# A change to a kernel

A Trainium2 kernel in Tile. Each change is traced through the code before it is run; then its result is given, and at the end why.

## The inputs

From the reference program:

~~~python
D_MODEL = 1024
BATCH = 1
SEQ = 1024
DEPTH = 2
N_MIXERS = 4
N_PER_MIXER = tuple((DEPTH - m + N_MIXERS - 1) // N_MIXERS for m in range(N_MIXERS))
PLE_DIM = 256
ROPE_THETA = 10000.0
EPS = 1e-6
Q_BLOCK = 128
D_FF = (-((-8 * D_MODEL) // 3) + 255) // 256 * 256
GLA_HEADS = 4
GLA_DK = D_MODEL // 2
GLA_DV = D_MODEL
GLA_HK = GLA_DK // GLA_HEADS
GLA_HV = GLA_DV // GLA_HEADS
GLA_RANK = 16
GLA_TAU = 16.0
GLA_CHUNK = 64
GLA_IN = 2 * GLA_DK + 2 * GLA_DV + 2 * GLA_RANK
DIFF_HEAD_DIM = 64
DIFF_HEADS = D_MODEL // (2 * DIFF_HEAD_DIM)
DIFF_IN = 3 * D_MODEL
SSD_D_INNER = 2 * D_MODEL
SSD_HEAD_DIM = 64
SSD_HEADS = SSD_D_INNER // SSD_HEAD_DIM
SSD_GROUPS = 8
SSD_STATE = 128
SSD_CONV = 5
SSD_CHUNK = 128
SSD_CONV_DIM = SSD_D_INNER + 2 * SSD_GROUPS * SSD_STATE
SSD_IN = SSD_D_INNER + SSD_CONV_DIM + 2 * SSD_HEADS
DIL_PAIRS = ((128, 1), (512, 4), (2048, 16))
DIL_GROUPS = len(DIL_PAIRS)
DIL_HEADS = 16
DIL_HEAD_DIM = 64
DIL_IN = 3 * DIL_GROUPS * DIL_WIDTH
~~~

The reference program's inputs, by name, type and shape:

~~~text
x: float32 [1, 1024, 1024]
p: float32 [2, 1, 1024, 256]
norm_mix: float32 [2, 1024]
norm_ffn: float32 [2, 1024]
ffn_w_in: float32 [2, 1024, 5632]
ffn_w_out: float32 [2, 2816, 1024]
ple_norm: float32 [2, 1024]
ple_w_gate: float32 [2, 1024, 1024]
ple_w_proj: float32 [2, 256, 1024]
gla_w_in: float32 [1, 1024, 3104]
gla_w_gate_f: float32 [1, 16, 512]
gla_b_gate_f: float32 [1, 512]
gla_w_gate_b: float32 [1, 16, 512]
gla_b_gate_b: float32 [1, 512]
gla_g_out: float32 [1, 256]
gla_w_out: float32 [1, 1024, 1024]
diff_w_in: float32 [1, 1024, 3072]
diff_g_q: float32 [1, 2, 64]
diff_g_k: float32 [1, 2, 64]
diff_lam_q1: float32 [1, 64]
diff_lam_k1: float32 [1, 64]
diff_lam_q2: float32 [1, 64]
diff_lam_k2: float32 [1, 64]
diff_g_sub: float32 [1, 128]
diff_w_out: float32 [1, 1024, 1024]
ssd_w_in: float32 [0, 1024, 6208]
ssd_conv_w: float32 [0, 5, 4096]
ssd_conv_b: float32 [0, 4096]
ssd_dt_bias_f: float32 [0, 32]
ssd_a_log_f: float32 [0, 32]
ssd_dt_bias_b: float32 [0, 32]
ssd_a_log_b: float32 [0, 32]
ssd_d: float32 [0, 32]
ssd_g_norm: float32 [0, 2048]
ssd_w_out: float32 [0, 2048, 1024]
dil_w_in: float32 [0, 1024, 9216]
dil_g_q: float32 [0, 3, 64]
dil_g_k: float32 [0, 3, 64]
dil_w_out: float32 [0, 1024, 1024]
~~~

## The kernel

This version passes the check below. Parts that the changes do not touch are left out, as marked.

~~~python
import itertools
import math
from contextlib import ExitStack
import concourse.bass as bass
import concourse.tile as tile
from concourse import mybir
from concourse._compat import with_exitstack
F32 = mybir.dt.float32
F32R = mybir.dt.float32r
U32 = mybir.dt.uint32
AF = mybir.ActivationFunctionType
ALU = mybir.AluOpType
AX = mybir.AxisListType
PSUM = bass.MemoryType.PSUM
DRAM = bass.MemoryType.DRAM
P = 128
S = 1024
D = 1024
KT = D // P
NT = S // P
DFF = 2816
NJ = DFF // P
NG = NJ // 2
EPS = 1e-6
GH = 4
GDV = 256
# ... lines 27 to 34 left out
ALL = slice(None)
# ... lines 36 to 41 left out
def f32(ap):
    return ap.bitcast(F32)
def sl(i, n=P):
    return slice(i * n, (i + 1) * n)
def both(pair, *idx):
    return pair[0][idx], pair[1][idx]
# ... lines 48 to 58 left out
):
# ... lines 60 to 62 left out
    const = ctx.enter_context(tc.tile_pool(name="const", bufs=1))
    praw = ctx.enter_context(tc.tile_pool(name="praw", bufs=4))
    pw = ctx.enter_context(tc.tile_pool(name="pw", bufs=6))
    ph = ctx.enter_context(tc.tile_pool(name="ph", bufs=8))
# ... lines 67 to 69 left out
    dram = ctx.enter_context(tc.tile_pool(name="dram", bufs=1, space=DRAM))
# ... lines 71 to 75 left out
    const.tile([P, 24], F32, name="pad0")
# ... lines 77 to 82 left out
    def ptA(name):
        return psA.tile([P, 2, 512], F32, tag="A", name=name)
    def ptB(name):
        return psB.tile([P, 512], F32, tag="B", name=name)
    def ht(name, shape=None):
        return ph.tile([P] + (shape or [D]), F32, tag="h", name=name)
    def rawt(name, shape=None):
        return praw.tile([P] + (shape or [D]), F32, tag="raw", name=name)
    def open_pool(name, side="left"):
        return tc.alloc_tile_pool(name=name, bufs=1, side=side, reuse_waits="tile")
    def hi_lo(src, hi, lo, lo_eng=None):
        nc.scalar.copy(hi, src)
        (lo_eng or nc.vector).tensor_tensor(lo, src, f32(hi), ALU.subtract)
    def load_w(src, shape, name, pair=None, lo_eng=None):
        raw = rawt(name + "_raw", shape)
        nc.sync.dma_start(raw, src)
        pair = pair or tuple(pw.tile([P] + shape, F32R, tag="w", name=f"{name}{i}") for i in range(2))
# ... lines 100 to 105 left out
    def block_t(pool, name, bufs=2):
        return pool.tile([P, 4, D], F32R, tag="x", name=name, bufs=bufs)
    def load_wout(w, pools, bufs, name, engs, lead=1):
        wo, raw = [], {}
        for k in range(-1, KT):
# ... lines 111 to 113 left out
            if k >= 0:
                if k % 4 == 0:
                    blk = [block_t(pools[k // 4], f"{name}{k}{z}", bufs) for z in range(2)]
# ... lines 117 to 119 left out
    def mm3(ps, lhs, rhs, start, stop, **kw):
        (lh, ll), (rh, rl) = lhs, rhs
        nc.tensor.matmul(ps, lh, rl, start=start, stop=False, **kw)
        nc.tensor.matmul(ps, ll, rh, start=False, stop=False, **kw)
        nc.tensor.matmul(ps, lh, rh, start=False, stop=stop, **kw)
# ... lines 125 to 130 left out
        g = const.tile([P, D], F32, tag="grow", name=name)
# ... lines 132 to 150 left out
    def half_tiles(pool, half, name, bufs=2):
# ... lines 152 to 161 left out
    def run(gen):
        last = None
        for last in gen:
# ... lines 165 to 170 left out
    def gla(hx, hx_pool, gain):
        w_in, w_out = gla_w_in[0], gla_w_out[0]
# ... lines 173 to 175 left out
        ob = pool.tile([P, NT, GDV], F32, name="ob")
# ... lines 177 to 191 left out
            c = const.tile([P, D], F32, tag="grow", name="gc")
# ... lines 193 to 201 left out
        class W:
# ... lines 203 to 210 left out
            def split(self, i, eng=nc.gpsimd):
                raw = self.raw.pop(i)
                pools = [(self.pool, self.tag), (self.pool, self.tag) if self.kt == KT else (ph, "h")]
                pair = tuple(z.tile([P, self.nk, self.ncol], F32R, tag=tag, name=f"{self.name}_{i}{j}")
                             for j, (z, tag) in enumerate(pools))
                nc.scalar.copy(pair[0], raw)
                flat = [z.rearrange("p k c -> p (k c)") for z in (pair[1], raw, f32(pair[0]))]
                for c in range(2):
                    eng.tensor_tensor(*(z[:, sl(c, self.nk * self.ncol // 2)] for z in flat), ALU.subtract)
                self.pair[i] = pair
# ... lines 221 to 247 left out
        def ple_proj(w, nm):
            raw, done = {}, None
            def evac(t, ps):
                for n in range(2):
                    r = pool.tile([P, 512], F32, tag="r", name=f"{nm}o{t}{n}", bufs=2)
                    nc.scalar.copy(r, ps[:, n, :])
                    nc.sync.dma_start(pp_dram[0][sl(t), sl(n, 512)], r)
# ... lines 255 to 258 left out
            def split(t):
                pair = pool.tile([P, 2, 2, P], F32R, tag="v", name=f"{nm}h{t}", bufs=7)
                hi_lo(raw[t // 2][:, :, sl(t % 2)], pair[:, 0], pair[:, 1])
                return pair[:, 0], pair[:, 1]
# ... lines 263 to 334 left out
        st = {}
# ... lines 336 to 344 left out
        def gx(h, d, half):
            tmp = st["gt", h, d, half]
            nc.scalar.activation(tmp[:, 0, :], tmp[:, 0, :], AF.Exp, scale=-1.0)
        def gl(h, d):
            for half in range(2):
                tmp = st["gt", h, d, half]
                nc.scalar.activation(tmp[:, 0, :], tmp[:, 0, :], AF.Ln, bias=1.0)
        def gs(h, d, half, eng=nc.gpsimd):
            tmp = st["gt", h, d, half]
# ... lines 354 to 393 left out
        def lo(x):
            qk = st["qk", x]
            nc.vector.tensor_tensor(qk[1], st["ex", x], f32(qk[0]), ALU.subtract)
        def kup(x):
            st["kp", x] = ps = ptB("kups%d_%d_%d" % x)[:, :P]
            nc.tensor.transpose(ps, st["ex", x][:, 1, :], ident)
        def kuh(x):
            pair_t(x, "ku", [P], 2)
            nc.scalar.copy(st["ku", x][0], st["kp", x])
        def kul(x):
            ku = st["ku", x]
            nc.vector.tensor_tensor(ku[1], st.pop(("kp", x)), f32(ku[0]), ALU.subtract)
        def vvh(x):
            pair_t(x, "vv", [GDV], 2)
            nc.scalar.copy(st["vv", x][0], vt[x[0], x[2]])
        def vvl(x):
            vv = st["vv", x]
            nc.vector.tensor_tensor(vv[1], vt[x[0], x[2]], f32(vv[0]), ALU.subtract)
        def sp(x):
            qk = st["qk", x]
            st["sp", x] = ps = ptB("sps%d_%d_%d" % x)[:, :P]
            mm3(ps, both(qk, ALL, 1), both(qk, ALL, 0), True, True)
# ... lines 416 to 421 left out
        def ph_(x):
            if x[1] == 0:
                pair_t(x, "p", [P], 2)
                nc.scalar.copy(st["p", x][0], scores[:, x[2], :])
        def pl(x):
            if x[1] == 0:
                p_ = st["p", x]
                nc.vector.tensor_tensor(p_[1], scores[:, x[2], :], f32(p_[0]), ALU.subtract)
# ... lines 430 to 437 left out
        def up(x):
            if not is_last(x):
                st["up", x] = ps = ptB("ups%d_%d_%d" % x)[:, :GDV]
                mm3(ps, st["ku", x], st["vv", x], True, True)
        def w(x):
# ... lines 443 to 448 left out
            else:
                y = prev(x)
                nc.vector.scalar_tensor_tensor(w_, st["w", y], alpha(y), ps, ALU.mult, ALU.add)
# ... lines 452 to 455 left out
        def sl_(x):
            if not is_last(x):
                s = st["s", x]
                nc.vector.scalar_tensor_tensor(s[1], st["w", x], alpha(x), f32(s[0]), ALU.mult, ALU.subtract)
        def op(x):
# ... lines 461 to 463 left out
            st["o", x] = ps = ptB("ops%d_%d_%d" % x)[:, :GDV]
            if d == 0:
                mm3(ps, st["p", x], st["vv", x], True, is_first(x))
            if not is_first(x):
                mm3(ps, both(st["qk", x], ALL, 0), st["s", prev(x)], d == 1, True)
        def oev(x):
            if x[1] == 1 and not is_first(x):
                nc.scalar.copy(ob[:, x[2], :], st.pop(("o", x)))
        def oad(x):
            h, d, t = x
            if d == 0:
# ... lines 475 to 478 left out
                else:
                    nc.vector.tensor_tensor(o, ob[:, t, :], ps, ALU.add)
        def osq(x):
            h, d, t = x
            if d == 0:
                nc.scalar.activation(ob[:, t, :], st["oo", x], AF.Square, accum_out=rs[:, h, t:t + 1])
        def og(x):
            h, d, t = x
            if d == 0:
                o = st.pop(("oo", x))
                nc.gpsimd.tensor_tensor(o, o, gcon["gout"], ALU.mult)
                nc.sync.dma_start(o_dram[sl(t), sl(h, GDV)], o)
                c = slice(t, t + 1) if h == GH - 1 else ALL
                if t == NT - 1 or h == GH - 1:
                    nc.gpsimd.tensor_scalar(rs[:, h, c], rs[:, h, c], 1.0 / GDV, EPS, ALU.mult, ALU.add)
# ... lines 494 to 499 left out
        def load_z():
            wz["raw"] = raw = rawt("wz_raw", [KT, 32])
            nc.sync.dma_start(raw, w_cols(w_in, 0, KT, 3072, 32))
        def split_z():
            wz["pair"] = pair = tuple(pw.tile([P, KT, P], F32R, tag="w", name=f"wz{i}") for i in range(2))
            all_, high = (z.rearrange("p k (i c) -> p k i c", c=32) for z in pair)
            raw = wz.pop("raw")
            nc.scalar.copy(all_[:, :, 0:3, :], raw.unsqueeze(2).broadcast_to([P, KT, 3, 32]))
            nc.gpsimd.tensor_tensor(all_[:, :, 3, :], raw, f32(all_[:, :, 0, :]), ALU.subtract)
            nc.scalar.copy(high[:, :, 0:3, :], f32(all_[:, :, 0:3, :]))
            nc.vector.tensor_tensor(high[:, :, 3, :], raw, raw, ALU.subtract)
# ... lines 511 to 515 left out
        def LX(t):
            xs[t] = ht(f"x{t}")
# ... lines 518 to 520 left out
        def SQ(t):
            ss = tiny.tile([P, 1], F32, tag="ss", name=f"nx{t}ss")
            nc.scalar.activation(ptA(f"nx{t}sq").rearrange("p a b -> p (a b)"), xs[t], AF.Square, accum_out=ss)
            rst[t] = rstd_of(ss, 1, 1.0 / D, f"nx{t}r")
        def MU(t):
            nc.vector.scalar_tensor_tensor(xs[t], xs[t], rst.pop(t), xs["g"], ALU.mult, ALU.mult)
        def TR(t):
            transpose_t(xs.pop(t), *hx_t(hx, t), f"nx{t}")
        def VM(t):
            if t % 2:
                vps[t // 2] = ptB(f"v0ps{t}").rearrange("p (b f) -> p b f", f=GDV)
            ps = vps[t // 2]
            for k in range(KT):
                mm3(ps[:, t % 2, :], hx_kt(hx, k, t), wv.at(k), k == 0, k == KT - 1)
            if t % 2 == 0:
                v_out(0)(t, ps)
        def ZM(half):
            ps = ptB(f"z{half}")
            for k in range(KT):
                for w, xk in zip(wz["pair"], hx_k(hx, k, half)):
                    nc.tensor.matmul(ps, w[:, k], xk, start=k == 0 and w is wz["pair"][0], stop=k == KT - 1 and w is wz["pair"][1])
            nc.scalar.copy(zT[:, sl(half, 512)], ps)
            low = zT[32:64, sl(half, 512)]
            nc.vector.tensor_tensor(low, ps[32:64, :], f32(low), ALU.subtract)
        def QK(n, half):
            if n not in qkps:
                qkps[n] = ptA(f"{n}0ps")
            for k in range(KT):
                mm3(qkps[n][:, half, :], {"q": wq, "k": wk}[n].at(k), hx_k(hx, k, half), k == 0, k == KT - 1)
            if half == 0:
                t = ht(n + "0T", [2, 512])
                {"q": qT, "k": kT}[n][0] = t.rearrange("p a b -> p (a b)")
                nc.scalar.copy(t, qkps[n])
# ... lines 554 to 560 left out
        def pump(amount):
            nonlocal due
            due += amount
            while due > 0:
                c = next(filler, None)
                if c is None:
# ... lines 567 to 580 left out
        def gate_l(t):
            new = ht if t < 2 else rawt
# ... lines 583 to 585 left out
        def gate_c(t):
            o, r = go.pop(t)
            nc.scalar.activation(r, r, AF.Silu)
            for h in range(GH):
                nc.vector.scalar_tensor_tensor(o[:, h, :], o[:, h, :], rs[:, h, t:t + 1], r[:, h, :], ALU.mult, ALU.mult)
            return o.rearrange("p a b -> p (a b)")
        wgen = load_wout(w_out, (hx_pool, hx_pool), 4, "gwo", (nc.vector, nc.gpsimd, nc.vector, nc.vector), 4)
        tiles = out_tiles(hs, x, wo, gate_l, gate_c, "go")
        calls, tick, LO, LEAD = 0, 0, len(steps), 7
        def core_step(s):
            nonlocal calls, tick
            for name, off in order:
                i = s + off
                if name == "F":
# ... lines 600 to 604 left out
                    if s >= LO:
                        if (tick in (0, LEAD) or tick >= 2 * LEAD and calls == KT + 1) and len(done) < 5:
                            done.extend(t for t in (next(tiles),) if t is not None)
                        tick += 1
                elif name == "W":
# ... lines 610 to 612 left out
                elif name[0] == "g":
# ... lines 614 to 616 left out
                elif 0 <= i < len(steps):
                    core[name](steps[i])
        start_ops = {
            "LX": LX, "GL": GL, "SQ": SQ, "MU": MU, "TR": TR, "VM": VM, "ZM": ZM,
            "wvL": lambda i: wv.load((i,)), "wqL": wq.load, "wkL": wk.load, "zL": load_z, "wgL": load_gates, "CL": load_consts,
            "wvS": lambda i: wv.split(i), "wvV": lambda i: wv.split(i, nc.vector), "wqS": lambda: wq.split(0),
            "wkS": lambda: wk.split(0), "wqV": lambda: wq.split(0, nc.vector), "wkV": lambda: wk.split(0, nc.vector),
# ... lines 624 to 630 left out
        with tc.manual_schedule(engines={E.PE, E.DVE, E.Activation, E.Pool}):
            for token in START.split():
# ... lines 633 to 639 left out
    def out_tiles(hs, h_dram, wo, load, comp, nm):
        src, pair = {}, {}
        for i in range(NT + 2):
            if i == 0:
                load(0)
            if i + 1 < NT:
                load(i + 1)
            if i < NT:
                hs.append(ht(f"{nm}h{i}"))
                nc.sync.dma_start(hs[i], h_dram[sl(i), :])
            if 1 <= i <= NT:
                pair[i - 1] = tuple(pw.tile([P, KT, P], F32R, tag="w", name=f"{nm}t{i}{j}") for j in range(2))
                transpose_t(src.pop(i - 1), pair[i - 1][0], pair[i - 1][1], f"{nm}t{i - 1}")
            if i < NT:
                src[i] = comp(i)
            if i >= 2:
                t = i - 2
                if (t, -1) in mid:
                    mid[t, -1]()
                for n in range(2):
                    ps = ptA(f"{nm}{t}{n}")[:, 0, :]
                    for k in range(KT):
                        mm3(ps, both(pair[t], ALL, k), both(wo[k], ALL, sl(n, 512)), k == 0, k == KT - 1)
                        if k % 2:
                            yield None
                    nc.vector.tensor_tensor(hs[t][:, sl(n, 512)], hs[t][:, sl(n, 512)], ps, ALU.add)
                    if (t, n) in mid:
                        mid[t, n]()
            yield i - 2
# ... lines 669 to 675 stand in the diff
        lo_half, hi_half = sl(0, 512), sl(1, 512)
        st = {}
        def nsq(t):
            nc.sync.dma_start(h_mid[sl(t), :], hs[t])
            if dbg is not None:
                nc.sync.dma_start(dbg[3 * layer, sl(t), :], hs[t])
            junk = pw.tile([P, D], F32, tag="w", name=f"nf{layer}{t}sq")
            ss = tiny.tile([P, 1], F32, tag="ss", name=f"nf{layer}{t}ss")
            nc.scalar.activation(junk, hs[t], AF.Square, accum_out=ss)
            st["r", t] = rstd_of(ss, 1, 1.0 / D, f"nf{layer}{t}r")
            st["xn", t] = junk if t == NT - 1 else hs[t]
        def nmul(t):
            nc.vector.scalar_tensor_tensor(st["xn", t], hs[t], st.pop(("r", t)), g, ALU.mult, ALU.mult)
            hs[t] = st.pop(("xn", t))
        def turn(src, t, i):
            ps = ptB(f"nf{layer}{t}t{i}").rearrange("p (k t) -> p k t", t=P)
            for k in range(4):
                nc.tensor.transpose(ps[:, k, :], src[:, sl(k)], ident)
            return ps
        def put(p, src, t, lo_eng=None):
            c = t // 2
            hi_lo(src.rearrange("p (k t) -> p k t", t=P) if len(src.shape) == 2 else src,
                  T[p][:, :, sl(c)], T[p][:, :, sl(4 + c)], lo_eng)
        def flat(ps):
            return ps.rearrange("p k t -> p (k t)")
        def put_x(t):
            if t % 2 == 0:
                for i, p in enumerate((1, 2)):
                    ps = turn(hs[t][:, sl(i, 512)], t, i)
                    put(p, ps, t)
                    nc.scalar.copy(hs[t][:, sl(i, 512)], flat(ps))
                return
            e, o = hs[t - 1], hs[t]
            a, b = (turn(o[:, sl(i, 512)], t, i) for i in range(2))
            t2 = pw.tile([P, 512], F32, tag="w", name=f"nf{layer}{t}t2")
            nc.scalar.copy(o[:, hi_half], flat(b))
            nc.vector.tensor_tensor(e[:, lo_half], flat(a), e[:, lo_half], ALU.subtract)
            nc.vector.tensor_tensor(o[:, lo_half], o[:, hi_half], flat(a), ALU.subtract)
            nc.vector.tensor_tensor(t2, o[:, hi_half], e[:, lo_half], ALU.subtract)
            nc.gpsimd.tensor_tensor(e[:, hi_half], e[:, hi_half], t2, ALU.subtract)
            put(6, t2, t)
            put(7, o[:, lo_half], t)
        def put_y(p, t):
            src, eng = {5: (hs[t][:, lo_half], nc.vector), 4: (hs[t][:, hi_half], nc.vector),
                        3: (hs[t + 1][:, hi_half], nc.vector if t == NT - 2 else nc.gpsimd)}[p]
            put(p, src, t, eng)
        def load_a(u, i):
            c0 = (u % 2) * DFF + (u // 2) * 256
            st["raw", u, i] = r = rawt(f"f{layer}_{u}a{i}", [4, 256])
            nc.sync.dma_start(r, w_cols(w_in, 4 * i, 4, c0, 256))
        def a_of(u, p):
            r0, r1 = st["raw", u, 0], st["raw", u, 1]
            if p in (5, 6):
                return st["tmp", u][p - 5].rearrange("p (k c) -> p k c", c=P)
# ... lines 730 to 736 stand in the diff
            s1, s2 = a_of(u, 5), a_of(u, 6)
            a11, a21, a22 = a_of(u, 1), a_of(u, 7), a_of(u, 4)
            nc.gpsimd.tensor_tensor(s1, a21, a22, ALU.add)
            nc.gpsimd.tensor_tensor(s2, s1, a11, ALU.subtract)
            nc.gpsimd.tensor_tensor(a21, a11, a21, ALU.subtract)
        def sums_a2(u):
            a12 = a_of(u, 2)
            nc.gpsimd.tensor_tensor(a12, a12, a_of(u, 6), ALU.subtract)
# ... lines 745 to 803 stand in the diff
            if p == 1 and u < NJ - 1:
                for i in range(2):
                    load_a(u + 1, i)
            if ("tmp", u) not in st and p in (5, 6, 7):
                sums_a(u)
            split_a(u, p)
            if p == 2:
                st["a12", u] = True
# ... lines 812 to 843 stand in the diff
                sub(b(6), b(3), b(5))
            elif p == 6:
                sub(b(4), b(2), b(6))
            elif p == 3:
                sub(b(7), b(3), b(7))
        def out_step(n):
            g, p, j = osteps[n]
            last = j == chunks[g][1] - 1
            if j == 0 and p == 1:
                st["X"] = [z[:, i, :] for z in [ptA(f"f{layer}o{g}x{i}") for i in range(2)] for i in range(2)]
                st["Y"] = [ptB(f"f{layer}o{g}y{i}") for i in range(4)]
# ... lines 855 to 876 stand in the diff
                nc.sync.dma_start(out_h[t], h_mid[sl(t), :])
        with tc.manual_schedule(engines={E.PE, E.DVE, E.Activation, E.Pool}):
            at = {"mul": 0, "put": 0}
            def advance(t, n):
                if n < 0:
                    while at["mul"] < t:
                        nmul(at["mul"])
                        at["mul"] += 1
                else:
                    behind = t - at["put"]
                    for _ in range(behind if n == 1 or t == NT - 1 else behind > 1):
                        if at["put"] < at["mul"]:
                            put_x(at["put"])
                            at["put"] += 1
                    if (t, n) == (NT - 1, 0):
                        for i in range(3):
                            prepare(i)
            for t in range(1, NT):
                for n in (-1, 0, 1):
                    mid[t, n] = lambda t=t, n=n: advance(t, n)
            for t in tiles:
                if t is None or t < 0:
                    continue
                if t == NT - 2:
                    for i in range(2):
                        load_a(0, i)
                nsq(t)
            T.update((p, block_t(hx_pools[i % len(hx_pools)], f"f{layer}T{p}", bufs)) for i, p in enumerate((5, 3, 4)))
            st["cr"] = block_t(hx_pools[-1], f"f{layer}cr", bufs).bitcast(F32)
            n = 0
            ready = 3
            for z in seq:
                if z == "M":
                    nmul(NT - 1)
                elif z == "X":
                    put_x(NT - 1)
                elif len(z) == 3:
                    put_y(*z[1:])
                else:
# ... lines 916 to 951 stand in the diff
                    early(0, out_h)
                if g == len(chunks) - 1 and (p, j) == (2, 1):
                    early(1, out_h)
            for _ in later:
                pass
            pool.release()
        return [out_h[t] for t in range(NT)]
    TILES = (0, 2, 4, 6, 1, 3, 5, 7)
    PLACE = {t: i for i, t in enumerate(TILES)}
    def ple_weights(layer, pools, bufs):
        blk = [block_t(pools[i % len(pools)], f"pg{layer}{i}", bufs) for i in range(4)]
        wgt = []
        def load():
# ... lines 965 to 976 stand in the diff
        def __init__(self, layer, g, wgt):
            self.layer, self.g, self.wgt, self.st = layer, g, wgt, {}
        def sq(self, t):
            nm = f"pn{self.layer}{t}"
            xn = pw.tile([P, D], F32, tag="w", name=nm + "xn")
            ss = tiny.tile([P, 1], F32, tag="ss", name=nm + "ss")
            nc.scalar.activation(xn, self.hs[t], AF.Square, accum_out=ss)
            self.st["xn", t] = xn, rstd_of(ss, 1, 1.0 / D, nm + "r")
        def mul(self, t):
            norm_mul(*self.st["xn", t], self.hs[t], self.g)
        def tr(self, t):
            nm = f"pn{self.layer}{t}"
            self.st["pair", t] = pair = tuple(pw.tile([P, KT, P], F32R, tag="w", name=f"{nm}{i}") for i in range(2))
            transpose_t(self.st.pop(("xn", t))[0], *pair, nm)
        def load(self, t):
            if t < NT:
                self.st["pp", t] = pp = self.scr.tile([P, D], F32, tag="pp", name=f"pl{self.layer}{t}pp", bufs=2)
                nc.sync.dma_start(pp, pp_dram[self.layer][sl(t), :])
        def gate(self, t, n, w=512):
            pair = self.st["pair", t]
            self.st["g", t, n] = ps = ptA(f"pl{self.layer}{t}g{n}")[:, 0, 0:w]
            for k in range(KT):
                mm3(ps, both(pair, ALL, k), both(self.wgt[k], ALL, sl(n, w)), k == 0, k == KT - 1)
        def add(self, t, n, w=512):
            sig = self.scr.tile([P, 512], F32, tag="sig", name=f"pl{self.layer}{t}s{n}", bufs=2)[:, 0:w]
            nc.scalar.activation(sig, self.st.pop(("g", t, n)), AF.Sigmoid)
            pp, h = (z[:, sl(n, w)] for z in (self.st["pp", t], self.hs[t]))
            nc.vector.tensor_tensor(sig, sig, pp, ALU.mult)
            nc.vector.tensor_tensor(h, h, sig, ALU.add)
        def nsq(self, t):
            nm = f"nd{t}"
            last = PLACE[t] == NT - 1
            junk = (pw if last else praw).tile([P, D], F32, tag="w" if last else "raw", name=nm + "sq")
            ss = tiny.tile([P, 1], F32, tag="ss", name=nm + "ss")
            nc.scalar.activation(junk, self.hs[t], AF.Square, accum_out=ss)
            self.st["nx", t] = self.hs[t] if 4 <= PLACE[t] < NT - 1 else junk, rstd_of(ss, 1, 1.0 / D, nm + "r")
# ... lines 1013 to 1016 left out
    class Values:
        def __init__(self):
            self.raws, self.wv = {}, {}
            self.dram = dram.tile([S, D], F32, name="v_dram")
        def load(self, b, i):
            if b < 4:
                self.raws[b, i] = r = rawt(f"dwv{b}{i}_raw", [4, 256])
                nc.sync.dma_start(r, w_cols(diff_w_in[0], 4 * i, 4, 2 * D + b * 256, 256))
        def split(self, b, i):
            if b < 4:
                self.wv[b, i] = tuple(ht(f"dwv{b}{i}{j}", [4, 256]) for j in range(2))
                hi_lo(self.raws.pop((b, i)), *(w.bitcast(F32R) for w in self.wv[b, i]))
        def blocks(self, hx, between):
            for b in range(4):
                for half in range(2):
                    ps = ptA(f"dv{b}{half}").rearrange("p a (b f) -> p (a b) f", f=256)
                    for i in range(4):
                        for k in range(KT):
                            w = tuple(w.bitcast(F32R)[:, k % 4] for w in self.wv[b, k // 4])
                            mm3(ps[:, i, :], hx_kt(hx, k, 4 * half + i), w, k == 0, k == KT - 1)
# ... lines 1037 to 1040 left out
                        if i == 2:
                            self.split(b + 1, half)
# ... lines 1043 to 1046 left out
                    v = pw.tile([P, 4, 256], F32, tag="w", name=f"dvo{b}{half}")
                    nc.scalar.copy(v, ps)
                    nc.sync.dma_start(self.dram[:, sl(b, 256)].rearrange("(k s p) f -> s p k f", s=2, p=P)[half], v)
                    yield
    def diff(hx, hx_pools, h_dram, val, between):
        w_in, w_out = diff_w_in[0], diff_w_out[0]
        pool = open_pool("diff")
        o_dram = dram.tile([S, D], F32, name="od_dram")
        gd = const.tile([P, D], F32, tag="grow", name="gd")
# ... lines 1056 to 1059 left out
        lam = rawt("lam", [6, 64])
        for i, a in enumerate((diff_lam_q1, diff_lam_q2, diff_lam_k1, diff_lam_k2)):
            nc.sync.dma_start(lam[:, i, :], a[0].partition_broadcast(P))
        def constants():
            nc.vector.tensor_scalar(gqk[:, 0:128], gqk[:, 0:128], ATT_SCALE, None, ALU.mult)
            nc.vector.tensor_scalar(gsub, gsub, 1.0 - LAMBDA_INIT, None, ALU.mult)
            nc.vector.tensor_tensor(lam[:, 4:6, :], lam[:, 0:2, :], lam[:, 2:4, :], ALU.mult)
            nc.vector.tensor_reduce(ls, lam[:, 4:6, :], AX.X, ALU.add)
            nc.scalar.activation(ls, ls, AF.Exp)
            nc.vector.tensor_tensor(neglam, ls[:, 1:2], ls[:, 0:1], ALU.subtract)
            nc.vector.tensor_scalar(neglam, neglam, -LAMBDA_INIT, None, ALU.add)
        N = DH * NT
        DRAIN = 0
        wq, wv, kst, qs, vs, st = {}, {}, {}, {}, {}, {}
# ... lines 1074 to 1076 left out
        def load_v(h):
            if h < DH:
                raws["h", h] = r = rawt(f"dv{h}_raw", [NT, P])
                nc.sync.dma_start(r, val.dram[:, sl(h)].rearrange("(k p) f -> p k f", p=P))
        def split_v(h):
            if h < DH:
                vs[h] = tuple(pw.tile([P, NT, P], F32R, tag="w", name=f"dv{h}{j}") for j in range(2))
                nc.scalar.copy(vs[h][0], raws["h", h])
        def lo_v(h, part):
            c = sl(part, 4)
            nc.vector.tensor_tensor(vs[h][1][:, c], raws["h", h][:, c], f32(vs[h][0][:, c]), ALU.subtract)
        def load_raw(hh, i):
            if hh < DH:
                raws[hh, i] = r = rawt(f"dqk{hh}{i}_raw", [4, 256])
                nc.sync.dma_start(r[:, :, 0:P], w_cols(w_in, 4 * i, 4, hh * P, P))
                nc.sync.dma_start(r[:, :, P:256], w_cols(w_in, 4 * i, 4, D + hh * P, P))
        def split_hi(hh, i):
            if hh < DH:
                src, tag = (ph, "h") if hh % 2 else (pw, "w")
                pair = tuple(src.tile([P, 4, 256], F32R, tag=tag, name=f"dw{hh}{i}{j}") for j in range(2))
                wq[hh, i] = pair
                nc.scalar.copy(pair[0], raws[hh, i])
        def split_lo(hh, i, eng, part=None):
            if hh < DH:
                pair, raw = wq[hh, i], raws[hh, i]
                c = ALL if part is None else sl(part, 2)
                eng.tensor_tensor(pair[1][:, c], raw[:, c], f32(pair[0][:, c]), ALU.subtract)
        def qkt(i, c):
            h, t = divmod(i, NT)
            ps = ptA(f"da{i}s{c}")
# ... lines 1107 to 1116 left out
        def ex(i, c):
            m, l = st["mx", i]
            st["e", i, c] = e = ht(f"da{i}e{c}", [2, 512])
            nc.scalar.activation(e, st.pop(("s", i, c)), AF.Exp, bias=m[:, c:c + 1], accum_out=l[:, c:c + 1])
        def coef(i):
# ... lines 1122 to 1125 left out
            nc.vector.scalar_tensor_tensor(cf, l[:, 0:1], neglam, r[:, 1:2], ALU.mult, ALU.mult)
            st["r", i], st["cf", i] = r, cf
        def d(i):
            e = st["e", i, 0]
            (nc.gpsimd if i >= N - DRAIN else nc.vector).scalar_tensor_tensor(e, st.pop(("e", i, 1)), st.pop(("cf", i)), e, ALU.mult, ALU.add)
        def T(i, j):
            e = st["e", i, 0].rearrange("p a b -> p (a b)")
            st["t", i, j] = ps = ptB(f"da{i}tp{j}").rearrange("p (k t) -> p k t", t=P)
            for k in range(4):
                nc.tensor.transpose(ps[:, k, :], e[:, sl(j * 4 + k)], ident)
        def hi(i, j):
# ... lines 1137 to 1139 left out
            nc.scalar.copy(st["dt", m][0][:, sl(j, 4), q, :], st["t", i, j])
        def lo(i, j):
            m, q = divmod(i, 2)
            dt = st["dt", m]
            nc.vector.tensor_tensor(dt[1][:, sl(j, 4), q, :], st.pop(("t", i, j)), f32(dt[0][:, sl(j, 4), q, :]),
                                    ALU.subtract)
        def AV(m):
            h = 2 * m // NT
            dt = st.pop(("dt", m))
            st["av", m] = av = ptB(f"da{m}av")
            for k in range(KT):
                mm3(av[:, 0:256], both(vs[h], ALL, k), tuple(z[:, k].rearrange("p a t -> p (a t)") for z in dt),
                    k == 0, k == KT - 1)
        def oc(m):
            st["oT", m] = oT = pool.tile([P, 2, P], F32, tag="oT", name=f"da{m}oT")
            nc.scalar.copy(oT, st.pop(("av", m))[:, 0:256].rearrange("p (a t) -> p a t", t=P))
        def ob(m):
            oT = st["oT", m]
            st["ob", m] = ps = ptB(f"da{m}ob").rearrange("p (a t) -> p a t", t=P)
            for j in range(2):
                nc.tensor.transpose(ps[:, j, :], oT[:, j, :], ident)
        def ocp(m):
            nc.scalar.copy(st["oT", m], st.pop(("ob", m))[:, 0:2, :])
# ... lines 1163 to 1169 left out
        def orr(m):
            st["rr", m] = rr = rstd_of(st.pop(("ss", m)), 2, 1.0 / P, f"da{m}rr")
            for j in range(2):
                nc.gpsimd.tensor_tensor(rr[:, j:j + 1], rr[:, j:j + 1], st.pop(("r", 2 * m + j))[:, 0:1], ALU.mult)
        def out_(m):
            h, t = divmod(2 * m, NT)
            oT, o, rr = (st.pop((z, m)) for z in ("oT", "o", "rr"))
            for j in range(2):
                nc.vector.scalar_tensor_tensor(o[:, j, :], oT[:, j, :], rr[:, j:j + 1], gsub, ALU.mult, ALU.mult)
            nc.sync.dma_start(o_dram[t * P:(t + 2) * P, sl(h)].rearrange("(j p) f -> p j f", p=P), o)
        def pmm(u):
            h, t = divmod(u, NT)
            st["dp", u] = ps = ptB(f"dp{u}")
            for k in range(KT):
                mm3(ps[:, 0:256], hx_kt(hx, k, PLACE[t]), both(wq[h, k // 4], ALL, k % 4), k == 0, k == KT - 1)
            st["rope", u] = rope = pool.tile([P, 2, 64], F32, tag="rope", name=f"rope{u}", bufs=2)
            nc.sync.dma_start(rope, c_rope[t])
        def sq(u):
            ps = st.pop(("dp", u))[:, 0:256]
            tmp = rawt(f"dp{u}tmp", [4, 256])
            st["p", u] = tmp
            nc.scalar.copy(tmp[:, 1, :], ps)
            nc.scalar.activation(tmp[:, 0, :], ps, AF.Square)
        def red(u):
            st["ss4", u] = ss = tiny.tile([P, 4], F32, tag="ss4", name=f"dp{u}ss")
            nc.vector.tensor_reduce(ss, g4(st["p", u][:, 0, :]), AX.X, ALU.add)
        def rstd(u):
            st["r4", u] = rstd_of(st.pop(("ss4", u)), 4, 1.0 / 64, f"dp{u}r")
        def n(u):
            qk = g4(st["p", u][:, 1, :])
            nc.vector.tensor_tensor(qk, qk, st.pop(("r4", u)).unsqueeze(2).broadcast_to([P, 4, 64]), ALU.mult)
        def g(u):
            qk = st["p", u][:, 1, :]
            nc.gpsimd.tensor_tensor(qk, qk, gqk, ALU.mult)
        def ab(u):
            tmp, rope = st["p", u], st.pop(("rope", u))
            qk, a, b = tmp[:, 1, :], tmp[:, 2, :], tmp[:, 3, :]
            nc.gpsimd.tensor_tensor(g4(a), g4(qk), rope[:, 0:1, :].broadcast_to([P, 4, 64]), ALU.mult)
            for s in range(2):
                nc.gpsimd.tensor_tensor(sw(b)[:, :, s, :], sw(qk)[:, :, 1 - s, :],
                                        rope[:, 1:2, sl(s, 32)].broadcast_to([P, 4, 32]), ALU.mult)
        def add(u):
            tmp = st["p", u]
            nc.gpsimd.tensor_tensor(tmp[:, 2, :], tmp[:, 2, :], tmp[:, 3, :], ALU.add)
        def hlh(u):
# ... lines 1215 to 1218 left out
            nc.scalar.copy(qq[:, :, 0:64], a[:, 0:2, :])
            nc.scalar.copy(kk[:, :, 0:64], a[:, 2:4, :])
            nc.scalar.copy(kk[:, :, 128:192], a[:, 2:4, :])
            st["hl", u] = (qq, kk)
        def hll(u):
            a = g4(st.pop(("p", u))[:, 2, :])
            for i, z in enumerate(st["hl", u]):
                nc.gpsimd.tensor_tensor(z[:, :, 64:128], a[:, 2 * i:2 * i + 2, :], f32(z[:, :, 0:64]), ALU.subtract)
        def tkm(u):
            kk = st["hl", u][1]
            st["tk", u] = tk = ptB(f"dp{u}tk").bitcast(F32R).rearrange("p (c t) -> p c t", t=P)
# ... lines 1230 to 1232 left out
        def tqm(u):
            qq = st["hl", u][0]
            st["tq", u] = tq = ptB(f"dp{u}tq").bitcast(F32R).rearrange("p (c t) -> p c t", t=P)
            for c in range(2):
                nc.tensor.transpose(tq[:, c, :], qq[:, c, :], identr)
        def tkc(u):
# ... lines 1239 to 1241 left out
            nc.scalar.copy(kst[h][:, :, sl(t)], f32(st.pop(("tk", u))))
        def tqc(u):
            qs[u] = pool.tile([P, 2, P], F32R, tag="q", name=f"dq{u}", bufs=9)
            nc.scalar.copy(qs[u], f32(st.pop(("tq", u))[:, 0:2, :]))
        stages = {"S0": lambda i: qkt(i, 0), "S1": lambda i: qkt(i, 1), "max0": lambda i: mx(i, 0), "max1": lambda i: mx(i, 1),
                  "exp0": lambda i: ex(i, 0), "exp1": lambda i: ex(i, 1), "coef": coef, "d": d,
                  "T0": lambda i: T(i, 0), "T1": lambda i: T(i, 1), "hi0": lambda i: hi(i, 0), "hi1": lambda i: hi(i, 1),
                  "lo0": lambda i: lo(i, 0), "lo1": lambda i: lo(i, 1),
                  "AV": AV, "oc": oc, "ob": ob, "ocp": ocp, "sq2": sq2, "orr": orr, "out": out_,
# ... lines 1251 to 1312 left out
        def ple_proj():
# ... lines 1314 to 1322 left out
            def split(i):
                pair = pw.tile([P, 2, 2, 256], F32R, tag="w", name=f"pp1h{i}")
                hi_lo(pr.pop(i), pair[:, 0], pair[:, 1], nc.gpsimd)
                return pair[:, 0], pair[:, 1]
# ... lines 1327 to 1376 left out
    hs, tiles = gla(hx, hx_pool, norm_mix[0])
    h_dram = dram.tile([S, D], F32, name="h_dram")
    for layer in range(2):
# ... lines 1380 to 1382 left out
        def ple_pool():
            wgt, gen = ple_weights(layer, pools, 4 // len(pools))
# ... lines 1385 to 1403 left out
        dst = h_dram if layer == 0 else out
# ... lines 1405 to 1409 left out
        with tc.manual_schedule(engines={E.PE, E.DVE, E.Activation, E.Pool}):
# ... lines 1411 to 1415 left out
            for i, t in enumerate(TILES):
                last, nxt = layer == 1 and i == NT - 1, i + 1 < NT
# ... lines 1418 to 1497 left out
~~~

## The check

Each version is built for the chip and then run in the instruction-level simulator with its race detector on. The run must end, and the outputs must be finite and agree with the reference within bounds. A version can fail by a data race, a semaphore race, a deadlock, NaN or inf, wrong values, a read of memory that it has not written, or a refusal by the build. The simulator fills memory that was never written with NaN and refuses most reads of bytes that still belong to an earlier tile. Tile gives a tile its slot at its first write; tiles of one tag take their slots in the order in which the code first writes them, while other ready work may be reordered; a deadlock over slots is found when the kernel is built.

## Change 1, to the kernel above

~~~diff
--- before.py
+++ after.py
@@ -669,7 +669,7 @@
     def ffn(layer, hs, tiles, g, hx_pools, bufs, next_pool, early):
         w_in, w_out = ffn_w_in[layer], ffn_w_out[layer]
         h_mid = dram.tile([S, D], F32, name=f"h_mid{layer}")
-        a_dram = dram.tile([8, NG, P, 512], F32, name=f"a_dram{layer}")
+        a_dram = dram.tile([8, NG, P, 2, 512], F32, name=f"a_dram{layer}")
         E = mybir.EngineType
         pool = open_pool(f"fx{layer}")
         T = {p: block_t(pool, f"f{layer}T{p}", 4) for p in (1, 2, 7, 6)}
@@ -730,7 +730,7 @@
             return {1: r0[:, :, 0:P], 7: r0[:, :, P:256], 2: r1[:, :, 0:P], 3: r1[:, :, 0:P], 4: r1[:, :, P:256]}[p]
         def sums_a(u):
             if u == 0:
-                st["tmp", u] = [st["cr"][:, 3 - i, hi_half] for i in range(2)]
+                st["tmp", u] = [st["cr"][:, 3, z] for z in (lo_half, hi_half)]
             else:
                 tmp = ht(f"f{layer}_{u}s", [2, 512])
                 st["tmp", u] = [tmp[:, i, :] for i in range(2)]
@@ -745,59 +745,71 @@
         def split_a(u, p):
             src = a_of(u, p)
             st["a", u, p] = w = pw.tile([P, 2, 4, P], F32R, tag="w", name=f"f{layer}_{u}w{p}")
-            hi_lo(src, w[:, 0], w[:, 1], nc.gpsimd if p in (4, 5) else nc.vector)
+            hi_lo(src, w[:, 0], w[:, 1])
         def prod(u, p):
-            nm = f"f{layer}_{u}ps{p}"
-            st["ps", u, p] = ps = ptB(nm) if p in (2, 7, 3) else ptA(nm)[:, 0, :]
+            bank = {2: "Z", 5: "Y", 3: "Y"}.get(p, "X")
+            if p in (1, 2, 5):
+                nm = f"f{layer}_{u}ps{p}"
+                st[bank, u] = ptA(nm)[:, 0, :] if p == 1 else ptB(nm)
+            ps = st[bank, u]
             w = st.pop(("a", u, p))
             for k in range(4):
-                mm3(ps, (w[:, 0, k], w[:, 1, k]), (T[p][:, k, lo_half], T[p][:, k, hi_half]), k == 0, k == 3)
+                mm3(ps, (w[:, 0, k], w[:, 1, k]), (T[p][:, k, lo_half], T[p][:, k, hi_half]), k == 0 and p in (1, 2, 5), k == 3,
+                    skip_group_check=True)
         def evac(u, p):
-            c11, c22, c21, c12 = (st["cr"][:, 2 * (u % 2) + i // 2, sl(i % 2, 512)] for i in range(4))
-            ps = st.pop(("ps", u, p))
-            if p == 1:
-                nc.scalar.copy(c11, ps)
-                return
-            if u < 2 and p == 2:
-                nc.vector.tensor_tensor(c21, c11, ps, ALU.add)
-                return
-            for dst, src in {6: ((c22, c11),), 7: ((c21, c22),), 5: ((c12, c22), (c22, c21)), 2: ((c11, c11),),
-                             3: ((c12, c12),), 4: ((c21, c21),)}[p]:
-                nc.vector.tensor_tensor(dst, src, ps, ALU.add)
-            if u < 2 and p == 6:
-                nc.scalar.copy(c11, c21)
-            jp, i = u // 2, {3: 0, 4: 1}.get(p)
-            if i is None:
-                return
+            u1, u2, u5 = (st["cr"].rearrange("p a (b c) -> p (a b) c", c=512)[:, 3 * (u % 2) + i, :] for i in range(3))
+            X, Y, Z = (st.get((b, u)) for b in "XYZ")
+            jp = u // 2
+            if p in (1, 6, 5):
+                nc.scalar.copy(*{1: (u1, X), 6: (u2, X), 5: (u5, Y)}[p])
+                if p != 5 or u > 1:
+                    return
+            if u < 2 and p in (7, 5):
+                if p == 7:
+                    return
+            i, z, part, ps = {2: (0, 0, u1, Z), 7: (1, 1, u5, X), 5: (1, 1, u5, X), 3: (0, 1, u2, Y), 4: (1, 0, None, X)}[p]
             if u % 2 == 0:
+                if ("sil", jp) not in st:
+                    st["sil", jp] = [ht(f"f{layer}_{jp}sil{q}", [2, 512]) for q in range(2)]
+                sil = st["sil", jp][i][:, z, :]
+                if part is not None:
+                    nc.vector.tensor_tensor(sil, part, ps, ALU.add)
+                nc.scalar.activation(sil, ps if part is None else sil, AF.Silu)
+            else:
+                sil = st["sil", jp][i][:, z, :]
+                if part is not None:
+                    nc.vector.tensor_tensor(part, part, ps, ALU.add)
+                nc.vector.tensor_tensor(sil, sil, ps if part is None else part, ALU.mult)
+                if p == 4:
+                    later_o.extend(sums_o(jp))
+        later_o = []
+        def sums_o(jp):
+            (x21, x11), (x22, x12) = ((z[:, 0, :], z[:, 1, :]) for z in st.pop(("sil", jp)))
+            tmp = {}
+            def sums(i):
                 if i == 0:
-                    st["sil", jp] = [ht(f"f{layer}_{jp}sil{z}", [2, 512]) for z in range(2)]
-                sil = st["sil", jp][i]
-                for z, c in enumerate(((c11, c12), (c21, c22))[i]):
-                    nc.scalar.activation(sil[:, z, :], c, AF.Silu)
-            else:
-                sil = st["sil", jp][i]
-                for z, c in enumerate(((c11, c12), (c21, c22))[i]):
-                    nc.gpsimd.tensor_tensor(sil[:, z, :], sil[:, z, :], c, ALU.mult)
-                if i == 1:
-                    sums_o(jp)
-        def sums_o(jp):
-            (x21, x11), (x22, x12) = (both((z[:, 0, :], z[:, 1, :]), ALL) for z in st.pop(("sil", jp)))
-            s1, s2 = (z for z in ht(f"f{layer}_{jp}o", [2, 512]).rearrange("p a b -> a p b"))
-            s4 = ht(f"f{layer}_{jp}o4", [512])
-            for p, z in ((1, x11), (2, x12), (4, x22)):
-                nc.sync.dma_start(a_dram[p, jp], z)
-            for p, dst, a, op, b in ((5, s1, x21, ALU.add, x22), (6, s2, s1, ALU.subtract, x11),
-                                     (7, x21, x11, ALU.subtract, x21), (3, s4, x12, ALU.subtract, s2)):
-                nc.gpsimd.tensor_tensor(dst, a, b, op)
-                nc.sync.dma_start(a_dram[p, jp], dst)
+                    s12 = ht(f"f{layer}_{jp}o", [2, 512])
+                    tmp["s1"], tmp["s2"] = s12[:, 0, :], s12[:, 1, :]
+                    nc.vector.tensor_tensor(tmp["s1"], x21, x22, ALU.add)
+                elif i == 1:
+                    nc.vector.tensor_tensor(x21, x11, x21, ALU.subtract)
+                elif i == 2:
+                    nc.vector.tensor_tensor(tmp["s2"], tmp["s1"], x11, ALU.subtract)
+                else:
+                    nc.vector.tensor_tensor(x12, x12, tmp["s2"], ALU.subtract)
+            def split(p):
+                src = {1: x11, 7: x21, 2: x12, 4: x22, 3: x12}.get(p)
+                pair = ht(f"f{layer}_{jp}o{p}", [2, 512]).bitcast(F32R)
+                hi_lo(tmp["s1" if p == 5 else "s2"] if src is None else src, pair[:, 0, :], pair[:, 1, :])
+                nc.sync.dma_start(a_dram[p, jp], f32(pair))
+            return [lambda f=f, i=i: f(i) for f, i in ((sums, 0), (sums, 1), (split, 1), (sums, 2), (split, 7), (split, 2), (split, 4),
+                                                       (sums, 3), (split, 5), (split, 6), (split, 3))]
         Y = lambda *pt: [("y",) + z for z in pt]
         seq = [(0, 1), "M", (0, 2), "X", (1, 1), *Y((5, 0)), (1, 2), *Y((5, 2), (3, 0), (4, 0)), (0, 6),
-               *Y((5, 4), (3, 2)), (0, 7), *Y((5, 6), (3, 4), (4, 2)), (1, 6), *Y((3, 6), (4, 4)), (1, 7), *Y((4, 6)),
-               (0, 5), (0, 3), (0, 4),
-               (1, 5), (1, 3), (1, 4)]
+               *Y((5, 4), (3, 2)), (1, 6), *Y((5, 6), (3, 4), (4, 2)), (0, 7), *Y((3, 6), (4, 4)), (1, 7), *Y((4, 6)),
+               (0, 5), (1, 5), (0, 3), (1, 3), (0, 4), (1, 4)]
         for u in range(2, NJ):
-            seq += [(u, p) for p in (1, 2, 6, 7, 5, 3, 4)]
+            seq += [(u, p) for p in (1, 2, 6, 5, 7, 3, 4)]
         prods = [z for z in seq if len(z) == 2]
         def prepare(n):
             u, p = prods[n]
@@ -812,32 +824,33 @@
             if ("a12", u) in st and ("tmp", u) in st:
                 del st["a12", u]
                 sums_a2(u)
-        chunks = ((0, 4), (4, 4), (8, 3))
+        chunks = ((0, 6), (6, 5))
         osteps = [(g, p, j) for g, (_, c) in enumerate(chunks)
                   for p in ((1, 5, 6, 3, 7, 4, 2) if g == len(chunks) - 1 else (1, 5, 6, 3, 7, 2, 4)) for j in range(c)]
         out_h = {}
         def open_out():
-            for i, z in enumerate(("b1", "b2", "t", "ar")):
-                st[z] = pool.tile([P, 4, D], F32, tag="x", name=f"f{layer}{z}", bufs=4)
+            for i in range(4):
+                st["blk", i] = pool.tile([P, 4, D], F32, tag="x", name=f"f{layer}blk{i}", bufs=4)
+        def b_row(i, j):
+            return st["blk", i][:, j, :] if j < 4 else st["blk", 2][:, 2 * i + j - 4, :]
         def load_b(g, i):
             jp, c = chunks[g]
             for j in range(c):
-                nc.sync.dma_start(st[("b1", "b2")[i]][:, j, :], w_out[sl(2 * (jp + j) + i), :])
-        def half(z, i):
-            return st[z].rearrange("p a (b c) -> p (a b) c", c=512)[:, i, :]
+                nc.sync.dma_start(b_row(i, j), w_out[sl(2 * (jp + j) + i), :])
         def b_of(p, j):
-            return {1: st["b1"][:, j, lo_half], 7: st["b1"][:, j, hi_half], 2: st["b2"][:, j, lo_half],
-                    3: st["b2"][:, j, hi_half]}.get(p, half("t", j))
-        def load_ar(n):
+            if p in (1, 7, 2, 3):
+                return b_row(p in (2, 3), j)[:, hi_half if p in (7, 3) else lo_half]
+            return st["blk", 3].rearrange("p a (b c) -> p (a b) c", c=512)[:, j, :]
+        def load_a_pair(n):
             g, p, j = osteps[n]
-            nc.sync.dma_start(half("ar", n % 4), a_dram[p, chunks[g][0] + j])
+            st["oa", n] = a = praw.tile([P, 2, 512], F32R, tag="raw", name=f"f{layer}o{n}a")
+            nc.sync.dma_start(f32(a), a_dram[p, chunks[g][0] + j])
         def split_o(n):
             g, p, j = osteps[n]
             b = lambda q: b_of(q, j)
-            sub = lambda dst, x, y: nc.gpsimd.tensor_tensor(dst, x, y, ALU.subtract)
-            st["o", n] = pair = [pw.tile([P, 2, 512], F32R, tag="w", name=f"f{layer}o{n}{z}") for z in "ab"]
-            for src, z in ((half("ar", n % 4), pair[0]), (b(p), pair[1])):
-                hi_lo(src, z[:, 0, :], z[:, 1, :])
+            sub = lambda dst, x, y: nc.vector.tensor_tensor(dst, x, y, ALU.subtract)
+            st["ob", n] = z = pw.tile([P, 2, 512], F32R, tag="w", name=f"f{layer}o{n}b")
+            hi_lo(b(p), z[:, 0, :], z[:, 1, :])
             if p == 1:
                 sub(b(5), b(7), b(1))
             elif p == 5:
@@ -855,22 +868,14 @@
             if j == 0 and p == 2 and g == len(chunks) - 1:
                 st["Y"] = [z[:, i, :] for z in [ptA(f"f{layer}o{g}z{i}") for i in range(2)] for i in range(2)]
             acc = st["X" if p in (1, 6, 7, 4) else "Y"]
-            a, b = st.pop(("o", n))
+            a, b = st.pop(("oa", n)), st.pop(("ob", n))
             for r in range(4):
                 mm3(acc[r], (a[:, 0, sl(r)], a[:, 1, sl(r)]), (b[:, 0, :], b[:, 1, :]), j == 0 and p in (1, 5, 2), last,
                     skip_group_check=True)
-            if not last:
-                return
-            for r in range(4):
-                h = {1: (1, 0), 2: (1, 0), 5: (0, 1), 7: (0, 1), 6: (1, 1), 3: (1, 1), 4: (0, 0)}[p]
-                h = out_h[2 * r + h[0]][:, sl(h[1], 512)]
-                if p in (2, 3, 4):
+                if last:
+                    h = {1: (1, 0), 2: (1, 0), 5: (0, 1), 7: (0, 1), 6: (1, 1), 3: (1, 1), 4: (0, 0)}[p]
+                    h = out_h[2 * r + h[0]][:, sl(h[1], 512)]
                     nc.vector.tensor_tensor(h, h, acc[r], ALU.add)
-                else:
-                    st["u"] = u = (st.get("u", -1) + 1) % 8
-                    u = half(("t", "ar")[u // 4], 4 + u % 4)
-                    nc.scalar.copy(u, acc[r])
-                    nc.gpsimd.tensor_tensor(h, h, u, ALU.add)
         def load_h():
             for t in range(NT):
                 out_h[t] = ht(f"f{layer}h{t}")
@@ -916,36 +921,37 @@
                     while ready < min(n + (4 if n < 6 else 5), len(prods)):
                         prepare(ready)
                         ready += 1
-                    if n == len(prods) - 4:
+                    if n == len(prods) - 5:
                         open_out()
                         load_b(0, 0)
-                        for q in range(4):
-                            load_ar(q)
+                        load_b(0, 1)
+                        for q in range(3):
+                            load_a_pair(q)
                     if n == len(prods) - 3:
-                        load_b(0, 1)
                         split_o(0)
-                    if n == len(prods) - 1:
+                    if n == len(prods) - 2:
                         split_o(1)
                     prod(*z)
                     u, p = z
-                    if p != 2 or u < 2:
-                        evac(u, p)
-                    if p == 6 and u >= 2:
-                        evac(u, 2)
+                    evac(u, p)
+                    if later_o:
+                        later_o.pop(0)()
                     n += 1
             mid.clear()
             load_h()
             later = next_pool()
             for n, (g, p, j) in enumerate(osteps):
-                if n + 4 < len(osteps):
-                    load_ar(n + 4)
+                if later_o:
+                    later_o.pop(0)()
+                if n + 3 < len(osteps):
+                    load_a_pair(n + 3)
                 if n + 2 < len(osteps):
                     split_o(n + 2)
                     if osteps[n + 2][1:] == (2, 0) and g + 1 < len(chunks):
                         load_b(g + 1, 0)
                     if osteps[n + 2][1:] == (4, 0) and g + 1 < len(chunks):
                         load_b(g + 1, 1)
-                if n >= 8 and n % 4 == 0:
+                if n >= 14 and n % 4 == 0:
                     next(later, None)
                 out_step(n)
                 if g == len(chunks) - 1 and (p, j) == (4, chunks[g][1] - 1):
@@ -965,12 +971,12 @@
             raw = {}
             for i in range(KT + 1):
                 if i < KT:
-                    raw[i] = rawt(f"pw{layer}{i}_raw")
+                    raw[i] = pw.tile([P, D], F32, tag="w", name=f"pw{layer}{i}_raw")
                     nc.sync.dma_start(raw[i], ple_w_gate[layer][sl(i), :])
                 k = i - 1
                 if k >= 0:
                     wgt.append(both(blk[2 * (k // 4):2 * (k // 4) + 2], ALL, k % 4))
-                    hi_lo(raw.pop(k), *wgt[k], nc.gpsimd)
+                    hi_lo(raw.pop(k), *wgt[k])
                 yield
         return wgt, load()
     class Ple:
~~~

### Trace

1. Hunks in order.
- `a_dram` gains a dim: `[8, NG, P, 2, 512]`, now holding hi/lo pairs.
- `sums_a`: the u=0 temporaries move to row 3 of `cr`.
- `split_a`: the low part always runs on VectorE.
- `prod`: banks X (ptA) and Y (ptB) accumulate over several products; Z (ptB) holds only p=2.
- `evac`: three `cr` halves per u parity; `sil` (tag "h") is filled by quarters.
- `sums_o`: returns 11 closures, run later from `later_o`; it takes `ht` tiles for s12 and for seven pairs.
- `seq`: order changes.
- `chunks` become (0,6),(6,5); b rows are spread over three of the four blocks.
- `load_a_pair` uses tag "raw", three steps ahead; `split_o` takes one "w" tile.
- `out_step`: adds straight from PSUM.
- Main loop: `later_o` is popped once per product, then once per out step.
- `ple_weights`: raws move from tag "raw" to tag "w".

2. Algebra of `evac`. X holds P1, then P1+P6, then +P7, then +P4. Y holds P5, then P5+P3. Z holds P2. p=2 gives u1+Z = P1+P2. p=7 gives u5+X = P5+P1+P6+P7. p=3 gives u2+Y = P1+P6+P5+P3. p=4 gives X = P1+P6+P7+P4. The removed code built the same four sums. For u<2, p=7 comes before p=5, so `if p == 7: return` defers that sum to p=5, when X has P7 but not yet P4. This agrees.

3. PSUM flags. `start` is true only at `k == 0 and p in (1, 2, 5)`, each on a newly taken tile. The Trainium skill's PSUM page says a matmul without `first_mm` adds where the bit is set, so p=6, 7, 4 add to X and p=3 adds to Y. For u=0 and 1 both X tiles are held at once: two "A" tiles, as many as `out_step` holds for its X list. Y0 and Y1 take two "B" tiles, and `out_step` holds four. ScalarE reading X between p=6 and p=7 is an ordinary tile read followed by a write, which Tile orders.

4. `cr` halves. There are 4*1024/512 = 8. Even u takes 0 to 2, odd u takes 3 to 5, and the u=0 temporaries take row 3, halves 6 and 7. No overlap. `cr` is created before `ready = 3` starts preparing (0,6), prods index 4; the three earlier prepares are (0,1), (0,2), (1,1), none of which calls `sums_a`. Closed.

5. `sums_o` arithmetic. s1 = x21+x22; x21 = x11-x21 after s1; s2 = s1-x11; x12 is split for p=2 before `(sums, 3)` overwrites it, and p=3 is split after. All match the removed sums. `src is None` arises only for p=5 and 6, which read s1 and s2, both written earlier in the list.

6. "raw" slots (4). At n = len-5 (product (21,6)), `ready` runs to min(n+5, len) = len, so every u=21 split is already written in the code. Three a pairs can then take slots whose readers are all issued. Later, at step n, pairs n to n+3 are live; the slot for n+3 comes from n-1, whose matmuls were emitted. Moving the `ple_weights` raws off this tag keeps that count.

7. "w" slots (6). From one gate raw to the next `next(later)` there are four `ob` tiles, then the next raw, then the first raw's split. That is six tiles, with the seventh requested after the split. Fits.

8. b rows. j<4 uses blk 0 or 1; j=4,5 uses blk 2 rows 0,1 for i=0 and 2,3 for i=1. blk 3 has 8 halves and j is at most 5. `load_b(g + 1, 0)` follows all p=7 splits, and `load_b(g + 1, 1)` follows the p=2 splits. Closed.

9. `a_dram` read after write. Pairs for g=0 need jp 0 to 5, written long before. Pairs for g=1 include jp=10 and are first loaded near n = 33+. The order of the code is therefore sound, provided the jp=10 closures can run.

10. "h" slots (8, from `ph = ... bufs=8`). Is there room for the jp=10 closures? At the last product, (21,4), u is odd and p is 4, so `later_o.extend(sums_o(jp))` adds 11 closures. The same trip runs `later_o.pop(0)()` once: `(sums, 0)`, which takes s12. Ten closures remain. Live "h" tiles now: `sil` 0, `sil` 1, s12, so three. The `sil` tiles keep readers up to `(split, 3)`, the eleventh closure; s12 is read until `(split, 6)`.

11. Next come `mid.clear()` and `load_h()`, which takes `out_h[t] = ht(f"f{layer}h{t}")` for eight t and writes each by `nc.sync.dma_start(out_h[t], h_mid[sl(t), :])`. No printed line drains `later_o` in between. At most five slots are free, so `out_h[0]` to `out_h[4]` get them, and `out_h[5]` must wait for a release of s12 or a `sil` tile.

12. Could that release come? The closures run at out steps n=0 to 9. The n=0 closure is `(sums, 1)`, which takes no tile. The n=1 closure is `(split, 1)`, with `pair = ht(f"f{layer}_{jp}o{p}", [2, 512])`, the next "h" tile in code order after `out_h[7]`. Its first write follows those of `out_h[5..7]`. Those wait on s12 and `sil`, whose last readers are themselves splits needing later "h" tiles (`o6`, `o3`), behind the same queue. The circle is closed: `out_h[5]` → release of s12/sil → splits → new "h" slot → after `out_h[5]`.

13. Could an `out_h` tile be released instead? Each receives adds from `out_step` through g=1, and those matmuls need `a_dram[p, 10]`, written by the very splits that are blocked. Even with other slot orders, DVE at n=5 adds into `out_h[1]`, `[3]`, `[5]` and `[7]` while closures are still pending. The removed `sums_o` ran wholly inside the last `evac`, before `load_h`, so its tiles had been read by then.

14. For earlier jp, 11 closures drain within the next 14 products, before the following extension, and no `load_h` intervenes. The fault is confined to jp=10 but occurs on every schedule.

15. Other places: `f32(a)` makes the pair load a plain F32 copy, with no cast; ScalarE and VectorE, the engines reading PSUM here, may do so. The finding that ranks first is the "h" slot cycle at the end of `ffn`, met when slots are assigned during the build. The forecast is a deadlock.

Verdict before the run: it deadlocks (chance of passing: 4 in 100).

### Result

The version deadlocked.

~~~text
DeadlockException: Deadlock detected!
Tile f0blk0_9734 (needed by I-9738, InstDMACopy from kernel.py::839) is waiting for a slot of tag 'x' of pool 'fx0' (bufs=4); all of that tag's slots are held by f0T1_5948, f0T2_5949, f0T6_5951, f0T7_5950.
Tile f0_2a0_6593 (needed by I-6594, InstDMACopy from kernel.py::725) is waiting for a slot of tag 'raw' of pool 'praw' (bufs=4); all of that tag's slots are held by f0_0a0_6529, f0_0a1_6531, f0_1a0_6583, f0_1a1_6585.
Tile gd_12165 (needed by I-12166, InstDMACopy from kernel.py::1063) is waiting for a slot of tag 'grow' of pool 'const' (bufs=1); all of that tag's slots are held by gp0_9858.
Tile f0_1s_6699 (needed by I-6700, InstTensorTensor from kernel.py::739) is waiting for a slot of tag 'h' of pool 'ph' (bufs=8); all of that tag's slots are held by f0_0sil0_6675, goh0_5672, goh1_5761, goh2_5823, goh3_5902, goh4_6011, goh5_6135, goh6_6238.
If the tiles on a line above must be live at the same time, raise bufs= for their tag or give some of them another tag.
  line 1500, in kernel: with _tile.TileContext(nc) as tc:
~~~

## Trying a fix

The message's "h" line starts the jam: `f0_1s` finds the 8 slots held by `goh0` to `goh6` and `f0_0sil0`. Changed `evac` first writes `sil` at (0,2), taking the slot left by `goh7`. Moving (1,6) to product index 5 makes `prepare` write `f0_1s` at n=2, before `put_y` (3,0) and (4,0) release `goh1` and `goh0`; the scheduled engines' later work queues behind it. The "x" and "raw" lines, likely also "grow", follow from that. A repair must delay `sil` until the Y puts are over: `cr` half u1 can hold P1+P2 until p=5. The same tag is overfilled at the end (trace steps 10 to 13): `load_h` takes eight tiles while ten closures wait, so they must run first.

~~~diff
--- before.py
+++ after.py
@@ -765,8 +765,12 @@
                 if p != 5 or u > 1:
                     return
-            if u < 2 and p in (7, 5):
-                if p == 7:
+            if u < 2 and p in (2, 7, 5):
+                if p == 2:
+                    nc.vector.tensor_tensor(u1, u1, Z, ALU.add)
+                if p != 5:
                     return
-            i, z, part, ps = {2: (0, 0, u1, Z), 7: (1, 1, u5, X), 5: (1, 1, u5, X), 3: (0, 1, u2, Y), 4: (1, 0, None, X)}[p]
+                evac(u, 0)
+            i, z, part, ps = {0: (0, 0, None, u1), 2: (0, 0, u1, Z), 7: (1, 1, u5, X), 5: (1, 1, u5, X), 3: (0, 1, u2, Y),
+                              4: (1, 0, None, X)}[p]
             if u % 2 == 0:
                 if ("sil", jp) not in st:
@@ -939,9 +943,9 @@
                     n += 1
             mid.clear()
+            while later_o:
+                later_o.pop(0)()
             load_h()
             later = next_pool()
             for n, (g, p, j) in enumerate(osteps):
-                if later_o:
-                    later_o.pop(0)()
                 if n + 3 < len(osteps):
                     load_a_pair(n + 3)
~~~

Before (0,5) the "h" tag now holds seven `goh` tiles and `f0_1s`, eight in all; `sil` comes after the last Y put. Half u1 has no other reader, and the `None` path applies Silu or the product to it unchanged. Draining before `load_h` lets `sil` and s12 be released before all eight `out_h` tiles are needed. Remaining risks are the late release of T6 and T7 for blk1 and blk3, and "w" or "raw" users in left-out lines. Chance of passing: 71 in 100.

The patched version passed the check.

The run confirms the forecast on the simulator, the patched version not having been run on a chip. The patch cures the fault. "Moving (1,6)" set nothing off: before the change it was prepared at n=3, still ahead of those puts. "must delay `sil` until the Y puts are over" is too strong: by the code, a first write of `sil` placed after that of `f0_1s` and after the puts (3,0) and (4,0) would find a slot. The drain, untested alone, gives up interleaving ten closures with the out steps.

## Why change 1 failed

A tile takes its slot at its first write, and the tiles of one tag are first written in code order; the check's text says so. The last free slot therefore goes to whichever first write the code places earliest. Before the change `sil` was created at p=3: (0,3) came after the last Y put, when the `goh` tiles had no readers left in the code. The slot freed by `nmul(NT - 1)` thus remained for u=1's temporaries.

On a chip. The build stops while the instructions are being ordered, so no program exists and nothing reaches a chip.

The trace in hindsight. The trace's forecast was right, but by a wrong cause: steps 10 to 13 place the cycle at `load_h` after jp=10, while the message places it at `f0_1s`. Step 4 looked only at the u=0 temporaries and never asked where u=1's come from.

Step 14, "confined to jp=10", is false: the reported cycle arises at products n=1 and n=2. Step 9, "near n = 33+", is false: g=0 has 42 steps, so g=1 loads begin at n=39. Step 10's "The `sil` tiles keep readers up to `(split, 3)`" is false of `sil` 0, whose last reader is `(split, 7)`, the fifth closure; that closure too needs a tile first written after `out_h[7]`, so the cycle at `load_h` stands.

The `load_h` cycle follows from the code, but no run showed it: the patched version mends both places at once.

To carry over. When an edit adds the first write of a pooled tile or moves it earlier, recount that tag's slots at each new first write and at the first writes after it, and check whether the last readers of the holders can run only after the waiting write, through engine order, data or the tag's order of first writes; begin with the prologue, where the previous phase's tiles are still live.
